# A change to a kernel

A Trainium2 kernel in Tile for eight cores. Each change is traced through the code before it is run; then its result is given, and at the end why.

## The inputs

From the reference program:

~~~python
D_MODEL = 1024
BATCH = 1
SEQ = 1024
DEPTH = 1
CTX_LEN = 256
GRID_W = 64
D_RNN = 1024
N_LRU_BLOCKS = 16
LRU_BLOCK = D_RNN // N_LRU_BLOCKS
CONV_W = 4
LRU_C = 8.0
N_HEADS = 16
HEAD_DIM = 64
D_NA = N_HEADS * HEAD_DIM
WIN_R = 8
WIN_C = 16
QBLK_C = 16
KBLK_C = 32
ROPE_BASE = 10000.0
N_EXPERTS = 16
D_EXPERT = 2048
EC_CAPACITY = 2
IN_SIZES = (D_RNN, D_RNN, D_NA, D_NA, D_NA, D_MODEL, D_MODEL)
N_IN = sum(IN_SIZES)
EPS = 1e-6
NEG_INF = -1e30
kernel_name = 'hybrid_rglru_natten_ecmoe_dit_layer'
_drawn_inputs = setup_float32
def setup_float32(seed: int = 0) -> dict:
    key = jax.random.key(0)
    ks = jax.random.split(key, 24)
    f32 = jnp.float32
    def nrm(k, shape, fan_in):
        return jax.random.normal(k, shape, f32) * (fan_in ** -0.5)
    def small(k, shape):
        return 0.02 * jax.random.normal(k, shape, f32)
    u = jax.random.uniform(ks[14], (DEPTH, 2, D_RNN), f32, minval=0.9, maxval=0.999)
    p = u ** (1.0 / LRU_C)
    lam = jnp.log(p) - jnp.log1p(-p)
    return {
        'x': jax.random.normal(ks[0], (BATCH, SEQ, D_MODEL), f32),
        'c': jax.random.normal(ks[1], (BATCH, D_MODEL), f32),
        'ctx': jax.random.normal(ks[2], (BATCH, CTX_LEN, D_MODEL), f32),
        'c_ctx': jax.random.normal(ks[3], (D_MODEL,), f32),
        'w_mod': nrm(ks[4], (DEPTH, D_MODEL, 6 * D_MODEL), D_MODEL),
        'b_mod': small(ks[5], (DEPTH, 6 * D_MODEL)),
        'w_in': nrm(ks[6], (DEPTH, D_MODEL, N_IN), D_MODEL),
        'b_in': small(ks[7], (DEPTH, N_IN)),
        'conv_w': nrm(ks[8], (DEPTH, CONV_W, D_RNN), CONV_W),
        'conv_b': small(ks[9], (DEPTH, D_RNN)),
        'lru_wa': nrm(ks[10], (DEPTH, 2, N_LRU_BLOCKS, LRU_BLOCK, LRU_BLOCK), LRU_BLOCK),
        'lru_ba': small(ks[11], (DEPTH, 2, D_RNN)),
        'lru_wi': nrm(ks[12], (DEPTH, 2, N_LRU_BLOCKS, LRU_BLOCK, LRU_BLOCK), LRU_BLOCK),
        'lru_bi': small(ks[13], (DEPTH, 2, D_RNN)),
        'lru_lambda': lam,
        'na_rpb': 0.1 * jax.random.normal(ks[15], (DEPTH, N_HEADS, 2 * WIN_R - 1, 2 * WIN_C - 1), f32),
        'w_proj_rnn': nrm(ks[16], (DEPTH, D_RNN, D_MODEL), D_RNN),
        'w_proj_na': nrm(ks[17], (DEPTH, D_NA, D_MODEL), D_NA),
        'w_out': nrm(ks[18], (DEPTH, D_MODEL, D_MODEL), D_MODEL),
        'w_router': nrm(ks[19], (DEPTH, D_MODEL, N_EXPERTS), D_MODEL),
        'w_exp_gate': nrm(ks[20], (DEPTH, N_EXPERTS, D_MODEL, D_EXPERT), D_MODEL),
        'w_exp_up': nrm(ks[21], (DEPTH, N_EXPERTS, D_MODEL, D_EXPERT), D_MODEL),
        'w_exp_down': nrm(ks[22], (DEPTH, N_EXPERTS, D_EXPERT, D_MODEL), D_EXPERT),
        'final_norm': 1.0 + small(ks[23], (D_MODEL,)),
    }
def setup_float32(seed=0):
    import zlib
    import numpy as np
    out = dict(_drawn_inputs(seed))
    spreads = {}
    factors = {'lru_ba': 22.211, 'lru_bi': 8.0, 'na_rpb': 23.407, 'final_norm': 8.725}
    for name, (base, spread) in spreads.items():
        noise = np.random.default_rng([zlib.crc32(name.encode()), seed]).standard_normal(out[name].shape)
        drawn = base * np.exp(spread * noise) if base else spread * noise
        out[name] = __import__('jax').numpy.asarray(drawn.astype(out[name].dtype))
    for name, factor in factors.items():
        out[name] = (out[name] * factor).astype(out[name].dtype)
    return out
def setup_inputs():
    return {k: jnp.asarray(v).astype(jnp.bfloat16) for k, v in setup_float32(0).items()}
~~~

## The kernel

This version passes the check below. Parts that the changes do not touch are left out, as marked.

~~~python
from contextlib import ExitStack
import ml_dtypes
import numpy as np
import concourse.bass as bass
from concourse import mybir
from concourse.kernels.custom_comms.mesh import (
    tile_mesh_allgather_device,
    tile_mesh_alltoall_device,
    tile_mesh_reducescatter_device,
)
F32 = mybir.dt.float32
BF16 = mybir.dt.bfloat16
# ... lines 13 to 16 left out
KS = (0, 8, 24, 32)
# ... lines 18 to 34 left out
def _tables():
    bf = ml_dtypes.bfloat16
    ident = np.eye(128, dtype=np.float32)
# ... lines 38 to 52 left out
    trig = np.concatenate([np.cos(ang), np.sin(ang)], axis=1).astype(bf)
# ... lines 54 to 58 left out
    for half in range(2):
        rr = r + 8 * half
        krr = kr + 4 * half
        rs = np.clip(rr - 4, 0, 8)
        rok = (krr[None, :] >= rs[:, None]) & (krr[None, :] < rs[:, None] + 8)
        for ty, j in ((0, 0), (1, 1), (2, 3)):
            cc = 16 * j + c
            cs = np.clip(cc - 8, 0, 48)
            kc = KS[j] + kk
            cok = (kc[None, :] >= cs[:, None]) & (kc[None, :] < cs[:, None] + 16)
            ok = rok[:, None, :, None] & cok[None, :, None, :]
            mask[:, half, ty] = np.where(ok, 0.0, -1e30).reshape(128, 12, 32)
    fcst = np.zeros((128, 1153), np.float32)
    fcst[:, 0:128] = ident
    fcst[:, 128:1152] = np.arange(1024)[None, :]
    fcst[:, 1152] = np.arange(128)
    return cst, trig, mask.reshape(128, 6 * 384).astype(bf), fcst
def kernel(tc, ins, outs):
    nc = tc.nc
    V, S, G, T, SP = nc.vector, nc.scalar, nc.gpsimd, nc.tensor, nc.sync
    pid = nc.partition_id()
# ... lines 80 to 84 left out
    identf_d = nc.inline_tensor(identf_np, name="identf_tab")
    rpb_d = nc.dram_tensor("rpb_pad", [1, 1088], BF16)
    tw_d = nc.dram_tensor("tw_scr", [16, 3 * 38 * 32], BF16)
    xg_d = nc.dram_tensor("xg_scr", [1024, 1024], BF16)
    def dump(name, ap):
        if DBG is not None:
            d = nc.dram_tensor("dbg_" + name, list(ap.shape), ap.dtype)
            SP.dma_start(d[:], ap)
    def mms(out_ap, pairs):
        n = len(pairs)
        for i, (l, r) in enumerate(pairs):
            T.matmul(out_ap, lhsT=l, rhs=r, start=(i == 0), stop=(i == n - 1))
    with (
# ... lines 98 to 103 stand in the diff
        def psM(shape, dt=F32, name="psM"):
            return PS.tile(shape, dt, name=name, tag="mm", bufs=3)
        def ps1(shape, dt=F32, name="ps1"):
            return PS.tile(shape, dt, name=name, tag="sm", bufs=1)
        def flat(ap):
            return ap.rearrange("p a b -> p (a b)")
        cnt = [0]
        def at(kb, shape, dt=BF16, name="t", bufs=None):
            cnt[0] += 1
            kw = {} if bufs is None else {"bufs": bufs, "tag": name}
            nm = f"{name}_{cnt[0]}" if bufs is None else name
            return M.tile(shape, dt, name=nm, offset=int(kb * 1024), **kw)
        SLOTS = [8 * i for i in range(8)] + [98 + 8 * i for i in range(5)] + [64 + 8 * i for i in range(4)]
# ... lines 117 to 119 left out
        ident = cst[:, 0:128]
        rotm = cst[:, 128:256]
        tri = cst[:, 256:384]
        prm = K.tile([128, 24], F32, name="prm")
# ... lines 124 to 132 left out
        if True:
# ... lines 134 to 136 left out
            win = at(84, [128, 8, 7, 128], name="win")
            xT = at(64, [128, 8, 1024], name="xT")
            cT = at(80, [128, 8, 256], name="cT")
            xraw = [at(98 + 2 * i, [128, 1024], name="xraw") for i in range(10)]
            wm = at(126, [128, 8, 6, 128], name="wm")
            wmv = ins["w_mod"][0].rearrange("(p j) (s n) -> p j s n", j=8, s=6)
            SP.dma_start(out=ccb[:, :, 0], in_=ins["c"][0].rearrange("(p j) -> p j", j=8))
            S.dma_start(out=ccb[:, :, 1], in_=ins["c_ctx"][:].rearrange("(p j) -> p j", j=8))
            for s in range(2):
                SP.dma_start(out=wm[:, :, s, :], in_=wmv[:, :, s, bass.ds(pid * 128, 128)])
            S.dma_start(
                out=prmm[:],
# ... lines 149 to 157 stand in the diff
            )
            G.dma_start(out=prmb[:, 7:11], in_=ins["conv_w"][0].rearrange("k p -> p k"))
            G.dma_start(out=prmb[:, 11:12], in_=ins["conv_b"][0].rearrange("(p o) -> p o", o=1))
            G.dma_start(out=prmb[:, 12:14], in_=ins["lru_ba"][0].rearrange("k p -> p k"))
            G.dma_start(out=prmb[:, 14:16], in_=ins["lru_bi"][0].rearrange("k p -> p k"))
            G.dma_start(out=prmb[:, 16:18], in_=ins["lru_lambda"][0].rearrange("k p -> p k"))
# ... lines 164 to 186 stand in the diff
                for hh in range(2):
                    wt[nm, hh] = slot(len(wt))
                    SP.dma_start(out=wt[nm, hh][:], in_=ins[nm][0].rearrange("(j p) n -> p j n", p=128)[:, :, 512 * hh:512 * hh + 512])
            SP.dma_start(out=wrt[:], in_=ins["w_router"][0].rearrange("(j p) e -> p j e", p=128))
            echunks = {}
            def eload(key, t_):
                e, part, a, b = key
                if part == "d":
                    src = ins["w_exp_down"][0, e].rearrange("(k p) d -> p k d", p=128)[:, 8 * b:8 * b + 8, 512 * a:512 * a + 512]
                else:
                    nm = "w_exp_gate" if part == "g" else "w_exp_up"
                    src = ins[nm][0, e].rearrange("(j p) f -> p j f", p=128)[:, :, 512 * a:512 * a + 512]
                SP.dma_start(out=t_[:], in_=src)
                echunks[key] = t_
            order = []
            for e in range(2):
                for q_ in range(4):
                    order += [(e, "g", q_, 0), (e, "u", q_, 0)]
                for dh in range(2):
                    order += [(e, "d", dh, 0), (e, "d", dh, 1)]
            CSLOT = [6, 7] + list(range(8, 17)) + list(range(0, 6)) + [6, 7] + list(range(8, 13))
            def loadc(lo, hi, tok=None):
                for n in range(lo, hi):
                    t_ = slot(CSLOT[n])
                    if tok is not None:
                        G.tensor_copy(out=t_[0:1, 0, 0:1], in_=tok)
                    eload(order[n], t_)
            loadc(0, 2)
            cth = K.tile([128, 16], F32, name="cth")
            ccf = ccb[:].rearrange("p j v -> p (j v)")
            S.activation(out=cth[:], in_=ccf, func=AF.Tanh, scale=0.5)
            V.scalar_tensor_tensor(out=cth[:], in0=cth[:], scalar=1.0, in1=ccf, op0=ALU.add, op1=ALU.mult)
            cs = K.tile([128, 8, 2], BF16, name="cs")
            V.tensor_scalar(out=cs[:].rearrange("p j v -> p (j v)"), in0=cth[:], scalar1=0.5, scalar2=None, op0=ALU.mult)
            V.tensor_copy(out=prm2[:], in_=prmm[:])
            mine1 = K.tile([128, 4], F32, name="mine1")
            pm = ps1([128, 4], name="pm")
            for s in range(2):
                mms(pm[:, 2 * s:2 * s + 2], [(wm[:, j, s, :], cs[:, j, :]) for j in range(8)])
            for s in range(2):
                S.activation(out=mine1[:, 2 * s:2 * s + 2], in_=pm[:, 2 * s:2 * s + 2], func=AF.Identity, bias=prm2[:, s:s + 1])
            tile_mesh_allgather_device(tc, mod1[:], mine1[:], "R p f -> S p R f", replica_groups=GROUPS)
# ... lines 229 to 236 stand in the diff
                    S.activation(out=junk[:], in_=xraw[i][:], func=AF.Square, accum_out=ss[:, i:i + 1])
                else:
                    V.tensor_tensor_reduce(
                        out=junk[:], in0=xraw[i][:], in1=xraw[i][:], scale=1.0, scalar=0.0,
                        op0=ALU.mult, op1=ALU.add, accum_out=ss[:, i:i + 1],
                    )
            def norm(i):
                if i % 2 == 0:
                    S.activation(out=sd[:, i:i + 2], in_=ss[:, i:i + 2], func=AF.Sqrt, scale=1.0 / 1024, bias=epst[:])
                    V.reciprocal(out=rs[:, i:i + 2], in_=sd[:, i:i + 2])
                xh = at(122, [128, 1024], name="xh", bufs=2)
                V.tensor_scalar(out=xh[:], in0=xraw[i][:], scalar1=rs[:, i:i + 1], scalar2=None, op0=ALU.mult)
                pt = psM([128, 8, 128], BF16, name="pt")
                for j in range(8):
                    T.transpose(pt[:, j, :], xh[:, j * 128:(j + 1) * 128], ident)
                dst = xT[:, :, i * 128:(i + 1) * 128] if i < 8 else cT[:, :, (i - 8) * 128:(i - 7) * 128]
                if i % 2 == 0:
                    V.tensor_copy(out=dst, in_=pt[:])
                else:
                    S.copy(out=dst, in_=pt[:])
            stat(0)
            stat(1)
            for g in range(5):
                if g < 4:
                    stat(2 * g + 2)
                    stat(2 * g + 3)
                norm(2 * g)
                norm(2 * g + 1)
            V.tensor_scalar(out=mod1[:, :, 2:4], in0=mod1[:, :, 2:4], scalar1=1.0, scalar2=None, op0=ALU.add)
            for j in range(8):
# ... lines 267 to 418 stand in the diff
            for b in range(2):
                T.transpose(pt[:, b, :], vcT[:, 128 * b:128 * b + 128], ident)
            S.copy(out=vcb[:], in_=pt[:])
            for rb in range(4):
                pt = psM([128, 4, 128], BF16, name="ptv")
# ... lines 424 to 436 stand in the diff
                tg = at(166, [128, 512], name="tg", bufs=1)
                S.activation(out=tg[:], in_=p[:], func=AF.Tanh, scale=0.5, bias=hbg[:, gi:gi + 1])
                G.tensor_scalar(
                    out=sg[:, 4 * c:4 * c + 4, 128 * gi:128 * gi + 128], in0=tg[:].rearrange("p (a b) -> p a b", b=128),
                    scalar1=0.5, scalar2=0.5, op0=ALU.mult, op1=ALU.add,
                )
            def scan(d):
                a_, th, o = gts[d, 2], gts[d, 3], gts[d, 0]
                if d == 0:
                    V.tensor_tensor_scan(out=o[:], data0=a_[:], data1=th[:], initial=0.0, op0=ALU.mult, op1=ALU.add)
                else:
                    V.tensor_tensor_scan(out=o[:, ::-1], data0=a_[:, ::-1], data1=th[:, ::-1], initial=0.0, op0=ALU.mult, op1=ALU.add)
            def yrnn_out():
                hs = gts[0, 2]
                G.tensor_tensor(out=hs[:, 0:1024], in0=gts[0, 0][:, 256:1280], in1=gts[1, 0][:, 0:1024], op=ALU.add)
                V.tensor_tensor(out=flat(yrnn[:]), in0=hs[:, 0:1024], in1=ygl[:], op=ALU.mult)
                tile_mesh_alltoall_device(tc, yrT[:], yrnn[:], replica_groups=GROUPS)
            st = {}
            def stA(it):
                half, j, h = it // 8, (it // 2) % 4, it % 2
                qv = qz[h][:, half, j].rearrange("p r c -> p (r c)")
                kv = kTr[:, 4 * half:4 * half + 12, KS[j]:KS[j] + 32]
                bt = bias[:, half, TY[j] * 2 + h, :]
                sc = psS("sc")
                T.matmul(sc[:, 0, 0:320], lhsT=qv, rhs=kv[:, 0:10, :], start=True, stop=False)
                T.matmul(sc[:, 1, 64:320], lhsT=qv, rhs=kcT[:], start=True, stop=True)
                T.matmul(sc[:, 1, 0:64], lhsT=qv, rhs=kv[:, 10:12, :], start=True, stop=False)
                T.matmul(sc[:, 0, 0:320], lhsT=ident, rhs=bt[:, 0:320], start=False, stop=True)
                T.matmul(sc[:, 1, 0:64], lhsT=ident, rhs=bt[:, 320:384], start=False, stop=True)
                nm = K.tile([128, 1], F32, name="nm", tag="nm", bufs=4)
                V.tensor_reduce(out=nm[:], in_=sc[:, :, 0:320], axis=AX.XY, op=ALU.max, negate=True)
                P = at(158, [128, 640], name="P", bufs=3)
                sm = K.tile([128, 1], F32, name="sm", tag="sm", bufs=4)
                S.activation(out=P[:].rearrange("p (a b) -> p a b", a=2), in_=sc[:, :, 0:320], func=AF.Exp, bias=nm[:], accum_out=sm[:])
                st[it] = [P, sm, None]
            def stB(it):
                P, sm, _ = st[it]
                pt = psM([128, 640], BF16, name="ptp")
# ... lines 475 to 481 stand in the diff
                st[it][2] = PT
            def stC(it):
                half, j, h = it // 8, (it // 2) % 4, it % 2
                _, sm, PT = st[it]
                ri = K.tile([128, 1], F32, name="ri", tag="ri", bufs=4)
                V.reciprocal(out=ri[:], in_=sm[:])
                if h == 0:
                    st["osb"] = at(157.5, [128, 128], name="osb", bufs=2)
                    st["po"] = ps1([128, 2, 64], name="po")
                osb, po = st["osb"], st["po"]
                pr = []
                for b in range(5):
                    vv = vb[:, half + b, j, 64 * h:64 * h + 64] if b < 3 else vcb[:, b - 3, 64 * h:64 * h + 64]
                    pr.append((PT[:, 128 * b:128 * b + 128], vv))
                mms(po[:, h], pr)
                V.tensor_scalar(out=osb[:, 64 * h:64 * h + 64], in0=po[:, h], scalar1=ri[:], scalar2=None, op0=ALU.mult)
                if h == 1:
                    pt = psM([128, 128], BF16, name="pto")
                    T.transpose(pt[:], osb[:], ident)
                    V.tensor_copy(out=ynr[:, 8 * half:8 * half + 8, 16 * j:16 * j + 16], in_=pt[:].rearrange("p (r c) -> p r c", c=16)[:, ::-1, ::-1])
            extra = {
                1: lambda: scan(0), 2: lambda: gate(0, 0), 3: lambda: scan(1), 4: lambda: gate(0, 1), 5: yrnn_out,
                7: lambda: gate(1, 0), 9: lambda: gate(1, 1), 10: lambda: loadc(2, 7),
                11: lambda: tile_mesh_alltoall_device(tc, sgT[:], sg[:], replica_groups=GROUPS),
            }
            for it in range(18):
                if it < 16:
                    stA(it)
                if 1 <= it <= 16:
                    stB(it - 1)
                if it >= 2:
                    stC(it - 2)
                if it in extra:
                    extra[it]()
            tile_mesh_alltoall_device(tc, ynT[:], yna[:], replica_groups=GROUPS)
        if True:
# ... lines 518 to 521 left out
            iota_p = identf[:, 1152:1153]
            SP.dma_start(out=xown[:], in_=ins["x"][0, bass.ds(pid * 128, 128), :])
            loadc(7, 11, ynT[0:1, 0, 0:1])
            SP.dma_start(out=identf[:], in_=identf_d[:])
            SP.dma_start(out=fnb[:], in_=ins["final_norm"][:].partition_broadcast(128))
# ... lines 527 to 530 left out
            for dst, s in ((g1b, 0), (g2b, 3)):
                pb = psS("pb")
                for r in range(8):
                    T.matmul(flat(pb[:])[:, 128 * r:128 * r + 128], lhsT=mod2b[:, r, s:s + 1].broadcast_to([128, 128]), rhs=ident, start=True, stop=True)
# ... lines 535 to 589 left out
            V.tensor_tensor(out=lg[:], in0=pl[:], in1=brt[:], op=ALU.add)
# ... lines 591 to 594 left out
            S.activation(out=ex[:], in_=lg[:], func=AF.Exp, bias=lm[:], accum_out=es[:])
# ... lines 596 to 598 left out
            V.tensor_scalar(out=flat(aff[:]), in0=ex[:], scalar1=er[:], scalar2=None, op0=ALU.mult)
            af = K.tile([128, 8, 2], F32, name="af")
            tile_mesh_alltoall_device(tc, af[:], aff[:], replica_groups=GROUPS)
            tile_mesh_allgather_device(tc, xg_d[:].rearrange("(r p) f -> r p f", p=128), xh[:], "R p f -> S R p f", replica_groups=GROUPS)
            loadc(11, 13, af[0:1, 0, 0:1])
            xeT = [at(159 + 2 * e, [128, 8, 128], name=f"xeT{e}") for e in range(2)]
            GT = at(163, [128, 2, 1024], name="GT")
# ... lines 606 to 610 left out
            abt, rkt = {}, {}
            def bcast(e):
                pb = psS("pabc")
                for r in range(8):
                    T.matmul(flat(pb[:])[:, 128 * r:128 * r + 128], lhsT=af[:, r, e:e + 1].broadcast_to([128, 128]), rhs=identf[:, 0:128], start=True, stop=True)
                ab = at(181, [128, 1024], F32, name="abc")
                S.copy(out=ab[:], in_=flat(pb[:]))
                abt[e] = ab
                rkt[e] = psS("rank")
            def compare(e, i):
                ab, rk = abt[e], rkt[e]
                C = at(185, [128, 1024], name="C", bufs=3)
                q_ = at(191, [128, 128], name="Q", bufs=2)
                a_i = af[:, i, e:e + 1]
                if i < 7:
                    V.tensor_scalar(out=C[:, 128 * (i + 1):], in0=ab[:, 128 * (i + 1):], scalar1=a_i, scalar2=None, op0=ALU.is_le)
                V.tensor_scalar(out=C[:, 0:128 * (i + 1)], in0=ab[:, 0:128 * (i + 1)], scalar1=a_i, scalar2=None, op0=ALU.is_lt)
                V.scalar_tensor_tensor(out=q_[:], in0=ab[:, 128 * i:128 * i + 128], scalar=a_i, in1=tri, op0=ALU.is_equal, op1=ALU.mult)
                def qmm():
                    T.matmul(flat(rk[:])[:, 128 * i:128 * i + 128], lhsT=ones[:], rhs=q_[:], start=False, stop=False)
                if i > 0:
                    qmm()
                for hh in range(2):
                    T.matmul(rk[:, hh, :], lhsT=ones[:], rhs=C[:, 512 * hh:512 * hh + 512], start=(i == 0), stop=(i == 7))
                if i == 0:
                    qmm()
            def pick(e):
                ab, rk = abt[e], rkt[e]
                dum = at(185, [128, 1024], name="C", bufs=3)
                V.scalar_tensor_tensor(out=dum[:], in0=flat(rk[:]), scalar=iota_p, in1=iota_t, op0=ALU.is_equal, op1=ALU.mult, accum_out=idxf[:, e:e + 1])
# ... lines 641 to 648 stand in the diff
                    T.transpose(pt[:, j, :], xe[:, 128 * j:128 * j + 128], ident)
                for j in range(8):
                    if j % 2 == 0:
                        S.activation(out=xeT[e][:, j, :], in_=pt[:, j, :], func=AF.Identity, scale=mod2[:, j, 2:3], bias=mod2[:, j, 1:2])
                    else:
                        V.tensor_scalar(out=xeT[e][:, j, :], in0=pt[:, j, :], scalar1=mod2[:, j, 2:3], scalar2=mod2[:, j, 1:2], op0=ALU.mult, op1=ALU.add)
            def ffn(e, q_, hid):
                pg = psM([128, 512], name="pg")
                pu = psM([128, 512], name="pu")
                for (pp, w) in ((pg, echunks[e, "g", q_, 0]), (pu, echunks[e, "u", q_, 0])):
                    for f in range(4):
                        mms(pp[:, 128 * f:128 * f + 128], [(w[:, j, 128 * f:128 * f + 128], xeT[e][:, j, :]) for j in range(8)])
                sl = at(175, [128, 512], F32, name="f5", bufs=3)
                S.activation(out=sl[:], in_=pg[:], func=AF.Silu)
                V.tensor_tensor(out=flat(hid[:, 4 * q_:4 * q_ + 4, :]), in0=pu[:], in1=sl[:], op=ALU.mult)
            def down(e, hh, hid):
                pd = psM([128, 512], name="pd")
                mms(pd[:], [(hid[:, k, :], echunks[e, "d", hh, k // 8][:, k % 8, :]) for k in range(16)])
                V.tensor_tensor(out=ye[:, e, 512 * hh:512 * hh + 512], in0=pd[:], in1=g2b[:, 512 * hh:512 * hh + 512], op=ALU.mult)
            def combine(hh):
                for i in range(8):
                    pc = psM([128, 512], name="pc")
                    mms(pc[:], [(GT[:, e, 128 * i:128 * i + 128], ye[:, e, 512 * hh:512 * hh + 512]) for e in range(2)])
                    if i % 2 == 0:
                        S.copy(out=mo[hh][:, i, :], in_=pc[:])
                    else:
                        V.tensor_copy(out=mo[hh][:, i, :], in_=pc[:])
                tile_mesh_reducescatter_device(tc, mred[hh][:], mo[hh][:], "R p S n -> S p n", replica_groups=GROUPS)
            bcast(0)
# ... lines 678 to 695 stand in the diff
            hid = at(167, [128, 16, 128], name="hid")
            for q_ in range(4):
                ffn(1, q_, hid)
            for hh in range(2):
                down(1, hh, hid)
                combine(hh)
            x2 = g1b
            for hh in range(2):
                hs_ = slice(512 * hh, 512 * hh + 512)
                V.tensor_tensor(out=x2[:, hs_], in0=x1[:, hs_], in1=mred[hh][:], op=ALU.add)
                half_sq(x2, hh, 2)
            r3 = rms_scale(2, "n3")
            fin = at(171, [128, 1024], name="fin")
            V.scalar_tensor_tensor(out=fin[:], in0=x2[:], scalar=r3[:], in1=fnb[:], op0=ALU.mult, op1=ALU.mult)
            fall = at(80, [128, 8, 1024], name="fall")
            tile_mesh_allgather_device(tc, fall[:], fin[:], "R p f -> S p R f", replica_groups=GROUPS)
            SP.dma_start(out=out[0].rearrange("(r p) d -> p r d", p=128), in_=fall[:])
~~~

## The check

Each version is built for the chip and then run in the instruction-level simulator with its race detector on. The run must end, and the outputs must be finite and agree with the reference within bounds. A version can fail by a data race, a semaphore race, a deadlock, NaN or inf, wrong values, a read of memory that it has not written, or a refusal by the build. The simulator fills memory that was never written with NaN and refuses most reads of bytes that still belong to an earlier tile. Tile gives a tile its slot at its first write; tiles of one tag take their slots in the order in which the code first writes them, while other ready work may be reordered; a deadlock over slots is found when the kernel is built.

## Change 1, to the kernel above

~~~diff
--- before.py
+++ after.py
@@ -98,6 +98,7 @@
         tc.sbuf_pool(name="keep", bufs=1) as K,
         tc.sbuf_pool(name="map", bufs=1) as M,
         tc.psum_pool(name="ps", bufs=1) as PS,
+        tc.manual_schedule(),
     ):
         def psS(name="psS"):
             return PS.tile([128, 2, 512], F32, name=name, tag="S", bufs=2)
@@ -149,9 +150,29 @@
                 in_=ins["b_mod"][0].rearrange("(s n) -> n s", s=6)[bass.ds(pid * 128, 128), :],
             )
             SP.dma_start(out=cst[:], in_=cst_d[:])
-            for i in range(10):
+            lw = at(142, [128, 4, 128], name="lw")
+            V.memset(lw[:], 0.0)
+            zrow = at(157.5, [1, 1088], name="zrow")
+            tw = at(159.75, [16, 3, 38, 32], name="tw")
+            V.memset(zrow[:], 0.0)
+            V.memset(tw[:, :, 0:4, :], 0.0)
+            V.memset(tw[:, :, 34:38, :], 0.0)
+            qz = [at(180 + 2 * h, [128, 2, 4, 8, 16], name=f"qz{h}") for h in range(2)]
+            V.memset(qz[0][64:128], 0.0)
+            V.memset(qz[1][0:64], 0.0)
+            epst = K.tile([128, 1], F32, name="epst")
+            V.memset(epst[:], 1e-6)
+            def xload(i):
                 src = ins["x"][0, i * 128:(i + 1) * 128, :] if i < 8 else ins["ctx"][0, (i - 8) * 128:(i - 7) * 128, :]
                 SP.dma_start(out=xraw[i][:], in_=src)
+            xload(0)
+            xload(1)
+            SP.dma_start(out=zrow[:, 64:64 + 930], in_=ins["na_rpb"][0].rearrange("(o h) r c -> o (h r c)", o=1))
+            for i in range(2, 8):
+                xload(i)
+            SP.dma_start(out=rpb_d[:], in_=zrow[:])
+            for i in range(8, 10):
+                xload(i)
             G.dma_start(
                 out=prmb[:, 0:7],
                 in_=ins["b_in"][0].rearrange("(s n) -> n s", s=7)[bass.ds(pid * 128, 128), :],
@@ -164,23 +185,33 @@
             winv = ins["w_in"][0].rearrange("(j p) (s n) -> p j s n", p=128, s=7)
             def wload(s):
                 SP.dma_start(out=win[:, :, s, :], in_=winv[:, :, s, bass.ds(pid * 128, 128)])
-            lw = at(142, [128, 4, 128], name="lw")
-            V.memset(lw[:], 0.0)
             wload(1)
             for g in range(2):
                 ps_ = slice(64 * g, 64 * g + 64)
                 SP.dma_start(out=lw[ps_, 0:2, 64 * g:64 * g + 64], in_=ins["lru_wa"][0, :, g].rearrange("d i j -> i d j"))
                 SP.dma_start(out=lw[ps_, 2:4, 64 * g:64 * g + 64], in_=ins["lru_wi"][0, :, g].rearrange("d i j -> i d j"))
-            for s in (3, 2):
-                wload(s)
+            wload(3)
+            for ty in range(3):
+                src = bass.AP(rpb_d, 64 + (0, -8, -16)[ty], [[1, 16], [31, 30], [1, 32]])
+                SP.dma_start(out=tw[:, ty, 4:34, :], in_=src)
+            for s in range(2, 6):
+                SP.dma_start(out=wm[:, :, s, :], in_=wmv[:, :, s, bass.ds(pid * 128, 128)])
+            wload(2)
             trig = at(138, [128, 2048], name="trig")
             SP.dma_start(out=trig[:], in_=trig_d[:])
+            SP.dma_start(out=tw_d[:], in_=tw[:].rearrange("p t h k -> p (t h k)"))
             wload(4)
-            for s in range(2, 6):
-                SP.dma_start(out=wm[:, :, s, :], in_=wmv[:, :, s, bass.ds(pid * 128, 128)])
             maskt = at(153, [128, 2, 3, 384], name="maskt")
             SP.dma_start(out=maskt[:].rearrange("p a b c -> p (a b c)"), in_=mask_d[:])
-            for s in (0, 5, 6):
+            wload(0)
+            bias = at(144, [128, 2, 6, 384], name="bias")
+            for half in range(2):
+                for ty in range(3):
+                    off = 1216 * ty + 32 * (4 if half == 0 else 0)
+                    for h in range(2):
+                        src = bass.AP(tw_d, off + 480 * h, [[32, 8], [3648, 16], [1, 384]])
+                        SP.dma_start(out=bias[:, half, 2 * ty + h, :], in_=src)
+            for s in (5, 6):
                 wload(s)
             wt = {}
             for nm in ("w_proj_rnn", "w_proj_na", "w_out"):
@@ -229,8 +260,6 @@
             ss = K.tile([128, 10], F32, name="ss")
             rs = K.tile([128, 10], F32, name="rs")
             sd = K.tile([128, 10], F32, name="sd")
-            epst = K.tile([128, 1], F32, name="epst")
-            V.memset(epst[:], 1e-6)
             def stat(i):
                 junk = at(118, [128, 1024], name="junk", bufs=2)
                 if i % 2 == 0:
@@ -267,152 +296,149 @@
                 V.tensor_scalar(out=xT[:, j, :], in0=xT[:, j, :], scalar1=mod1[:, j, 2:3], scalar2=mod1[:, j, 0:1], op0=ALU.mult, op1=ALU.add)
                 S.activation(out=cT[:, j, :], in_=cT[:, j, :], func=AF.Identity, scale=mod1[:, j, 3:4], bias=mod1[:, j, 1:2])
             V.tensor_copy(out=prm[:, 0:18], in_=prmb[:, 0:18])
+            def zmm(ps_ap, s, src, c0, n):
+                mms(ps_ap, [(win[:, j, s, :], src[:, j, c0:c0 + n]) for j in range(8)])
+            hb = K.tile([128, 4], F32, name="hb")
+            sp4 = K.tile([128, 2], F32, name="sp4")
+            nsp4 = K.tile([128, 2], F32, name="nsp4")
+            bq = K.tile([128, 1], F32, name="bq")
+            dg = at(143, [128, 4, 128], name="dg")
+            S.activation(out=sp4[:], in_=prm[:, 16:18], func=AF.Softplus, scale=-1.0)
+            V.tensor_scalar(out=hb[:], in0=prm[:, 12:16], scalar1=0.5, scalar2=None, op0=ALU.mult)
+            V.tensor_scalar(out=bq[:], in0=prm[:, 2:3], scalar1=0.125, scalar2=None, op0=ALU.mult)
+            for k in range(4):
+                V.tensor_scalar(out=dg[:, k, :], in0=ident, scalar1=prm[:, 7 + k:8 + k], scalar2=None, op0=ALU.mult)
+            xrm = at(98, [128, 1028], name="xrm")
+            xrc = at(100.5, [128, 260], name="xrc")
+            xc = at(101.5, [128, 1536], name="xc")
+            for t_, n in ((xrm, 1024), (xrc, 256)):
+                V.memset(t_[:, 0:2], 0.0)
+                V.memset(t_[:, n + 2:n + 4], 0.0)
+            kT = at(184, [128, 1024], name="kT")
+            kcT = at(186, [128, 256], name="kcT")
+            vT = at(173, [128, 1024], name="vT")
+            vcT = at(175, [128, 256], name="vcT")
+            yna = at(191, [128, 8, 128], name="yna")
+            ynr = flat(yna[:]).rearrange("p (r c) -> p r c", c=64)
+            kTr = kT[:].rearrange("p (r c) -> p r c", c=64)
+            sg = at(187, [128, 8, 256], name="sg")
+            hbg = K.tile([128, 2], F32, name="hbg")
+            V.tensor_scalar(out=hbg[:], in0=prm[:, 5:7], scalar1=0.5, scalar2=None, op0=ALU.mult)
+            yrnn = at(193, [128, 8, 128], name="yrnn")
+            gts = {}
+            def zev(s, src, c0, n, dst, scale=None, bias_=None):
+                p = psM([128, n], name="pz")
+                zmm(p[:], s, src, c0, n)
+                kw = {} if scale is None else {"scale": scale}
+                S.activation(out=dst, in_=p[:], func=AF.Identity, bias=prm[:, s:s + 1] if bias_ is None else bias_, **kw)
+            def qk_a(which, c):
+                nat = at(167, [128, 512], name="nat", bufs=2)
+                if which == 0:
+                    zev(2, xT, 512 * c, 512, nat[:], 0.125, bq[:])
+                else:
+                    zev(3, xT, 512 * c, 512, nat[:])
+                return nat
+            def qk_b(which, c, nat):
+                m1 = at(169, [128, 512], name="m1", bufs=2)
+                m2 = at(171, [128, 512], name="m2", bufs=2)
+                cs_ = slice(512 * c, 512 * c + 512)
+                p2 = psM([128, 512], name="prot")
+                T.matmul(p2[:], lhsT=rotm, rhs=nat[:], start=True, stop=True)
+                V.tensor_tensor(out=m1[:], in0=nat[:], in1=trig[:, cs_], op=ALU.mult)
+                V.tensor_tensor(out=m2[:], in0=p2[:], in1=trig[:, 1024 + 512 * c:1536 + 512 * c], op=ALU.mult)
+                if which == 0:
+                    for h in range(2):
+                        hp = slice(64 * h, 64 * h + 64)
+                        V.tensor_tensor(
+                            out=qz[h][hp, c, :, ::-1, ::-1], in0=m1[hp].rearrange("p (r j c) -> p j r c", j=4, c=16),
+                            in1=m2[hp].rearrange("p (r j c) -> p j r c", j=4, c=16), op=ALU.add,
+                        )
+                else:
+                    V.tensor_tensor(out=kT[:, cs_], in0=m1[:], in1=m2[:], op=ALU.add)
+            def conv(src, s0, d0, n):
+                p = psM([128, n], name="pconv")
+                mms(p[:], [(dg[:, k, :], src[:, s0 + k:s0 + k + n]) for k in range(4)])
+                V.tensor_scalar(out=xc[:, d0:d0 + n], in0=p[:], scalar1=prm[:, 11:12], scalar2=None, op0=ALU.add)
+            def lgate(gi, d):
+                g_ = at((110, 105)[gi], [128, 1280], F32 if gi == 0 else BF16, name=f"gt{gi}", bufs=2)
+                p = psS("pgate")
+                p2 = psM([128, 256], name="pgate2")
+                for c in range(2):
+                    T.matmul(p[:, c, :], lhsT=lw[:, gi * 2 + d, :], rhs=xc[:, 256 * d + 512 * c:256 * d + 512 * c + 512], start=True, stop=True)
+                T.matmul(p2[:], lhsT=lw[:, gi * 2 + d, :], rhs=xc[:, 256 * d + 1024:256 * d + 1280], start=True, stop=True)
+                S.activation(out=g_[:, 0:1024], in_=flat(p[:]), func=AF.Tanh, scale=0.5, bias=hb[:, gi * 2 + d:gi * 2 + d + 1])
+                S.activation(out=g_[:, 1024:1280], in_=p2[:], func=AF.Tanh, scale=0.5, bias=hb[:, gi * 2 + d:gi * 2 + d + 1])
+                gts[d, gi] = g_
+            def coef(d):
+                a_ = at(120, [128, 1280], F32, name="a_", bufs=2)
+                th = at(130, [128, 1280], name="th", bufs=2)
+                S.activation(out=a_[:], in_=gts[d, 0][:], func=AF.Exp, scale=nsp4[:, d:d + 1], bias=nsp4[:, d:d + 1])
+                S.activation(out=th[:], in_=gts[d, 0][:], func=AF.Tanh, scale=sp4[:, d:d + 1], bias=sp4[:, d:d + 1])
+                G.tensor_tensor(out=gts[d, 0][:], in0=a_[:], in1=a_[:], op=ALU.mult)
+                gts[d, 2], gts[d, 3] = a_, th
+            def igate(d):
+                V.scalar_tensor_tensor(out=gts[d, 1][:], in0=gts[d, 1][:], scalar=1.0, in1=xc[:, 256 * d:256 * d + 1280], op0=ALU.add, op1=ALU.mult)
+            zev(1, xT, 0, 512, xrm[:, 2:514])
+            zev(1, xT, 512, 512, xrm[:, 514:1026])
+            zev(1, cT, 0, 256, xrc[:, 2:258])
+            V.tensor_scalar(out=nsp4[:], in0=sp4[:], scalar1=-4.0, scalar2=None, op0=ALU.mult)
+            V.tensor_scalar(out=sp4[:], in0=sp4[:], scalar1=4.0, scalar2=None, op0=ALU.mult)
+            nat = qk_a(1, 0)
+            conv(xrc, 0, 0, 256)
+            conv(xrm, 0, 256, 512)
+            conv(xrm, 512, 768, 512)
+            V.tensor_copy(out=xc[:, 1280:1536], in_=xc[:, 0:256])
+            zev(3, cT, 0, 256, kcT[:])
+            qk_b(1, 0, nat)
+            lgate(0, 0)
+            lgate(1, 0)
             mine2 = K.tile([128, 4], F32, name="mine2")
             pm2 = ps1([128, 4], name="pm2")
             for q_, s in enumerate((2, 3, 4, 5)):
                 mms(pm2[:, q_:q_ + 1], [(wm[:, j, s, :], cs[:, j, 0:1]) for j in range(8)])
             V.tensor_tensor(out=mine2[:], in0=pm2[:], in1=prm2[:, 2:6], op=ALU.add)
             V.tensor_scalar(out=mine2[:, 2:3], in0=mine2[:, 2:3], scalar1=1.0, scalar2=None, op0=ALU.add)
-            zrow = at(157.5, [1, 1088], name="zrow")
-            G.memset(zrow[:], 0.0)
-            G.dma_start(out=zrow[:, 64:64 + 930], in_=ins["na_rpb"][0].rearrange("(o h) r c -> o (h r c)", o=1))
-            G.dma_start(out=rpb_d[:], in_=zrow[:])
-            tw = at(159.75, [16, 3, 38, 32], name="tw")
-            G.memset(tw[:, :, 0:4, :], 0.0)
-            G.memset(tw[:, :, 34:38, :], 0.0)
-            for ty in range(3):
-                src = bass.AP(rpb_d, 64 + (0, -8, -16)[ty], [[1, 16], [31, 30], [1, 32]])
-                G.dma_start(out=tw[:, ty, 4:34, :], in_=src)
-            G.dma_start(out=tw_d[:], in_=tw[:].rearrange("p t h k -> p (t h k)"))
-            bias = at(144, [128, 2, 6, 384], name="bias")
-            for half in range(2):
-                for ty in range(3):
-                    off = 1216 * ty + 32 * (4 if half == 0 else 0)
-                    for h in range(2):
-                        src = bass.AP(tw_d, off + 480 * h, [[32, 8], [3648, 16], [1, 384]])
-                        G.dma_start(out=bias[:, half, 2 * ty + h, :], in_=src)
+            nat = qk_a(1, 1)
+            coef(0)
+            igate(0)
+            qk_b(1, 1, nat)
+            lgate(0, 1)
+            lgate(1, 1)
+            nat = qk_a(0, 0)
+            coef(1)
             tile_mesh_allgather_device(tc, mod2[:], mine2[:], "R p f -> S p R f", replica_groups=GROUPS)
-            for half in range(2):
-                for ty in range(3):
-                    for h in range(2):
-                        G.tensor_tensor(
-                            out=bias[:, half, ty * 2 + h, :], in0=bias[:, half, ty * 2 + h, :],
-                            in1=maskt[:, half, ty, :], op=ALU.add,
-                        )
-            def zmm(ps_ap, s, src, c0, n):
-                mms(ps_ap, [(win[:, j, s, :], src[:, j, c0:c0 + n]) for j in range(8)])
-            hb = K.tile([128, 4], F32, name="hb")
-            V.tensor_scalar(out=hb[:], in0=prm[:, 12:16], scalar1=0.5, scalar2=None, op0=ALU.mult)
-            sp4 = K.tile([128, 2], F32, name="sp4")
-            nsp4 = K.tile([128, 2], F32, name="nsp4")
-            S.activation(out=sp4[:], in_=prm[:, 16:18], func=AF.Softplus, scale=-1.0)
-            V.tensor_scalar(out=nsp4[:], in0=sp4[:], scalar1=-4.0, scalar2=None, op0=ALU.mult)
-            V.tensor_scalar(out=sp4[:], in0=sp4[:], scalar1=4.0, scalar2=None, op0=ALU.mult)
-            dg = at(143, [128, 4, 128], name="dg")
-            for k in range(4):
-                V.tensor_scalar(out=dg[:, k, :], in0=ident, scalar1=prm[:, 7 + k:8 + k], scalar2=None, op0=ALU.mult)
-            bq = K.tile([128, 1], F32, name="bq")
-            V.tensor_scalar(out=bq[:], in0=prm[:, 2:3], scalar1=0.125, scalar2=None, op0=ALU.mult)
-            xrm = at(98, [128, 1028], name="xrm")
-            xrc = at(100.5, [128, 260], name="xrc")
-            for t_, n in ((xrm, 1024), (xrc, 256)):
-                V.memset(t_[:, 0:2], 0.0)
-                V.memset(t_[:, n + 2:n + 4], 0.0)
-            xc = at(101.5, [128, 1536], name="xc")
-            qz = [at(180 + 2 * h, [128, 2, 4, 8, 16], name=f"qz{h}") for h in range(2)]
-            kT = at(184, [128, 1024], name="kT")
-            kcT = at(186, [128, 256], name="kcT")
-            V.memset(qz[0][64:128], 0.0)
-            V.memset(qz[1][0:64], 0.0)
-            vT = at(173, [128, 1024], name="vT")
-            vcT = at(175, [128, 256], name="vcT")
-            def qk(which, c):
-                nat = at(167, [128, 512], name="nat", bufs=2)
-                m1 = at(169, [128, 512], name="m1", bufs=2)
-                m2 = at(171, [128, 512], name="m2", bufs=2)
-                cs_ = slice(512 * c, 512 * c + 512)
-                p = psM([128, 512])
-                zmm(p[:], 2 + which, xT, 512 * c, 512)
-                if which == 0:
-                    S.activation(out=nat[:], in_=p[:], func=AF.Identity, scale=0.125, bias=bq[:])
-                else:
-                    S.activation(out=nat[:], in_=p[:], func=AF.Identity, bias=prm[:, 3:4])
-                def rest():
-                    p2 = psM([128, 512])
-                    T.matmul(p2[:], lhsT=rotm, rhs=nat[:], start=True, stop=True)
-                    G.tensor_tensor(out=m1[:], in0=nat[:], in1=trig[:, cs_], op=ALU.mult)
-                    V.tensor_tensor(out=m2[:], in0=p2[:], in1=trig[:, 1024 + 512 * c:1536 + 512 * c], op=ALU.mult)
-                    if which == 0:
-                        for h in range(2):
-                            hp = slice(64 * h, 64 * h + 64)
-                            V.tensor_tensor(
-                                out=qz[h][hp, c, :, ::-1, ::-1], in0=m1[hp].rearrange("p (r j c) -> p j r c", j=4, c=16),
-                                in1=m2[hp].rearrange("p (r j c) -> p j r c", j=4, c=16), op=ALU.add,
-                            )
-                    else:
-                        V.tensor_tensor(out=kT[:, cs_], in0=m1[:], in1=m2[:], op=ALU.add)
-                return rest
-            for c in range(2):
-                p = psM([128, 512])
-                zmm(p[:], 1, xT, 512 * c, 512)
-                S.activation(out=xrm[:, 2 + 512 * c:514 + 512 * c], in_=p[:], func=AF.Identity, bias=prm[:, 1:2])
-            p = psM([128, 256])
-            zmm(p[:], 1, cT, 0, 256)
-            S.activation(out=xrc[:, 2:258], in_=p[:], func=AF.Identity, bias=prm[:, 1:2])
-            rk0 = qk(1, 0)
-            for (src, s0, d0, n) in ((xrc, 0, 0, 256), (xrm, 0, 256, 512), (xrm, 512, 768, 512)):
-                p = psM([128, 512])
-                mms(p[:, 0:n], [(dg[:, k, :], src[:, s0 + k:s0 + k + n]) for k in range(4)])
-                V.tensor_scalar(out=xc[:, d0:d0 + n], in0=p[:, 0:n], scalar1=prm[:, 11:12], scalar2=None, op0=ALU.add)
-            V.tensor_copy(out=xc[:, 1280:1536], in_=xc[:, 0:256])
-            rk0()
-            gts = {}
+            igate(1)
+            qk_b(0, 0, nat)
+            nat = qk_a(0, 1)
             for d in range(2):
-                rk = qk(1, 1) if d == 0 else qk(0, 0)
-                for gi in range(2):
-                    g_ = at((110, 105)[gi], [128, 1280], F32 if gi == 0 else BF16, name=f"gt{gi}", bufs=2)
-                    p = psS("pgate")
-                    for c in range(2):
-                        T.matmul(p[:, c, :], lhsT=lw[:, gi * 2 + d, :], rhs=xc[:, 256 * d + 512 * c:256 * d + 512 * c + 512], start=True, stop=True)
-                    S.activation(out=g_[:, 0:1024], in_=flat(p[:]), func=AF.Tanh, scale=0.5, bias=hb[:, gi * 2 + d:gi * 2 + d + 1])
-                    p = psM([128, 256])
-                    T.matmul(p[:], lhsT=lw[:, gi * 2 + d, :], rhs=xc[:, 256 * d + 1024:256 * d + 1280], start=True, stop=True)
-                    S.activation(out=g_[:, 1024:1280], in_=p[:], func=AF.Tanh, scale=0.5, bias=hb[:, gi * 2 + d:gi * 2 + d + 1])
-                    gts[d, gi] = g_
-                rk()
-                a_ = at(120, [128, 1280], F32, name="a_", bufs=2)
-                th = at(130, [128, 1280], name="th", bufs=2)
-                S.activation(out=a_[:], in_=gts[d, 0][:], func=AF.Exp, scale=nsp4[:, d:d + 1], bias=nsp4[:, d:d + 1])
-                S.activation(out=th[:], in_=gts[d, 0][:], func=AF.Tanh, scale=sp4[:, d:d + 1], bias=sp4[:, d:d + 1])
-                G.tensor_tensor(out=gts[d, 0][:], in0=a_[:], in1=a_[:], op=ALU.mult)
-                V.scalar_tensor_tensor(out=gts[d, 1][:], in0=gts[d, 1][:], scalar=1.0, in1=xc[:, 256 * d:256 * d + 1280], op0=ALU.add, op1=ALU.mult)
-                gts[d, 2], gts[d, 3] = a_, th
-            rq = qk(0, 1)
-            rq()
-            for d in range(2):
-                th = gts[d, 3]
-                V.scalar_tensor_tensor(out=th[:], in0=gts[d, 0][:], scalar=1.0, in1=th[:], op0=ALU.add, op1=ALU.mult)
-            for c in range(2):
-                p = psM([128, 512])
-                zmm(p[:], 4, xT, 512 * c, 512)
-                S.activation(out=vT[:, 512 * c:512 * c + 512], in_=p[:], func=AF.Identity, bias=prm[:, 4:5])
-            for s, dst in ((3, kcT), (4, vcT)):
-                p = psM([128, 256])
-                zmm(p[:], s, cT, 0, 256)
-                S.activation(out=dst[:], in_=p[:], func=AF.Identity, bias=prm[:, s:s + 1])
+                V.scalar_tensor_tensor(out=gts[d, 3][:], in0=gts[d, 0][:], scalar=1.0, in1=gts[d, 3][:], op0=ALU.add, op1=ALU.mult)
+            zev(4, xT, 0, 512, vT[:, 0:512])
+            qk_b(0, 1, nat)
+            zev(4, xT, 512, 512, vT[:, 512:1024])
+            zev(4, cT, 0, 256, vcT[:])
+            vTr = vT[:].rearrange("p (r c) -> p r c", c=64)
+            vw = at(176, [128, 4, 512], name="vw")
+            for rh in range(2):
+                for j in range(4):
+                    G.tensor_copy(
+                        out=vw[:, j, 256 * rh:256 * rh + 256].rearrange("p (r c) -> p r c", c=32),
+                        in_=vTr[:, 8 * rh:8 * rh + 8, KS[j]:KS[j] + 32],
+                    )
             for d in range(2):
                 S.activation(out=gts[d, 3][:], in_=gts[d, 3][:], func=AF.Sqrt, scale=0.25, bias=0.0)
-            vTr = vT[:].rearrange("p (r c) -> p r c", c=64)
-            vw = at(176, [128, 4, 512], name="vw")
-            for j in range(4):
-                G.tensor_copy(out=vw[:, j].rearrange("p (r c) -> p r c", c=32), in_=vTr[:, :, KS[j]:KS[j] + 32])
-            for d in range(2):
-                V.tensor_tensor(out=gts[d, 3][:], in0=gts[d, 3][:], in1=gts[d, 1][:], op=ALU.mult)
             ygl = at(136, [128, 1024], name="ygl")
             p = psS("pyg")
             for c in range(2):
                 zmm(p[:, c, :], 0, xT, 512 * c, 512)
             S.activation(out=ygl[:], in_=flat(p[:]), func=AF.Gelu_apprx_tanh, bias=prm[:, 0:1])
+            for half in range(2):
+                for ty in range(3):
+                    V.tensor_tensor(
+                        out=bias[:, half, ty * 2:ty * 2 + 2, :], in0=bias[:, half, ty * 2:ty * 2 + 2, :],
+                        in1=maskt[:, half, ty:ty + 1, :].broadcast_to([128, 2, 384]), op=ALU.add,
+                    )
+            for d in range(2):
+                V.tensor_tensor(out=gts[d, 3][:], in0=gts[d, 3][:], in1=gts[d, 1][:], op=ALU.mult)
             vb = at(153, [128, 4, 4, 128], name="vb")
             vcb = at(157, [128, 2, 128], name="vcb")
             pt = psM([128, 2, 128], BF16, name="ptc")
@@ -424,13 +450,6 @@
                 for j in range(4):
                     T.transpose(pt[:, j, :], vw[:, j, 128 * rb:128 * rb + 128], ident)
                 S.copy(out=vb[:, rb], in_=pt[:])
-            yna = at(191, [128, 8, 128], name="yna")
-            ynr = flat(yna[:]).rearrange("p (r c) -> p r c", c=64)
-            kTr = kT[:].rearrange("p (r c) -> p r c", c=64)
-            sg = at(187, [128, 8, 256], name="sg")
-            hbg = K.tile([128, 2], F32, name="hbg")
-            V.tensor_scalar(out=hbg[:], in0=prm[:, 5:7], scalar1=0.5, scalar2=None, op0=ALU.mult)
-            yrnn = at(193, [128, 8, 128], name="yrnn")
             def gate(gi, c):
                 p = psM([128, 512])
                 zmm(p[:], 5 + gi, xT, 512 * c, 512)
@@ -475,7 +494,7 @@
                 for b in range(5):
                     T.transpose(pt[:, 128 * b:128 * b + 128], P[:, 128 * b:128 * b + 128], ident)
                 PT = at(161.75, [128, 640], name="PT", bufs=3)
-                if it % 2 == 0:
+                if it % 4 == 0:
                     V.tensor_copy(out=PT[:], in_=pt[:])
                 else:
                     S.copy(out=PT[:], in_=pt[:])
@@ -641,8 +660,9 @@
                 V.tensor_copy(out=idxu[e][:], in_=idxf[:, e:e + 1])
                 xe = at(192, [128, 1024], name="xe")
                 G.indirect_dma_start(xe[:], None, xg_d[:], bass.IndirectOffsetOnAxis(ap=idxu[e][:], axis=0))
-                V.scalar_tensor_tensor(out=GT[:, e], in0=flat(rk[:]), scalar=iota_p, in1=ab[:], op0=ALU.is_equal, op1=ALU.mult)
                 return xe
+            def gates_of(e):
+                V.scalar_tensor_tensor(out=GT[:, e], in0=flat(rkt[e][:]), scalar=iota_p, in1=abt[e][:], op0=ALU.is_equal, op1=ALU.mult)
             def dispatch(e, xe):
                 pt = psM([128, 8, 128], BF16, name="ptxe")
                 for j in range(8):
@@ -678,18 +698,20 @@
             for i in range(8):
                 compare(0, i)
             xe0 = pick(0)
+            gates_of(0)
             loadc(13, 17, xe0[0:1, 0:1])
             dispatch(0, xe0)
             hid = at(167, [128, 16, 128], name="hid")
             bcast(1)
             for q_ in range(4):
                 ffn(0, q_, hid)
-                loadc(17 + 2 * q_, min(19 + 2 * q_, 24))
                 if q_ < 3:
                     for i in range(3 * q_, min(8, 3 * q_ + 3)):
                         compare(1, i)
                 else:
                     xe1 = pick(1)
+                    gates_of(1)
+                    loadc(17, 24, xe1[0:1, 0:1])
             down(0, 0, hid)
             dispatch(1, xe1)
             down(0, 1, hid)
~~~

### Trace

1. The hunks in order.
   - (a) `tc.manual_schedule()` joins the `with` list.
   - (b) Memsets of `lw`, `zrow`, `tw`, `qz`, `epst` move up, to VectorE where they were on GpSimd. The `zrow` load and `rpb_d` store go to the SP queue among the `xload` calls.
   - (c) The SP loads are reordered; the `tw`, `tw_d` and `bias` DMAs move from GpSimd to SP.
   - (d) `epst` is dropped from its old place.
   - (e) The projection section is rewritten: `zev`, `qk_a`, `qk_b`, `conv`, `lgate`, `coef`, `igate`; `m1` and the mask add go to VectorE; `vw` copies are split by `rh`; `mine2` moves.
   - (f) Late definitions of `yna`, `sg`, `hbg`, `yrnn` are removed, since they now stand earlier.
   - (g) `it % 2` becomes `it % 4` in `stB`.
   - (h) `gates_of` is split from `pick`.
   - (i) `loadc(17, 24, xe1[0:1, 0:1])` replaces the stepwise loads.

2. Hunk (a). Read as keeping the written order per engine, it raises a question: does any tile get its first write before an overlapping earlier tile has its last access in the text? That would be a slot deadlock if the last access stands behind that first write, in its engine's order or through what other engines wait for. The map in KiB is:
   - `xraw` 98–118, `junk` 118–122, `xh` 122–126, `wm` 126–138, `trig` 138–142, `lw` 142–143, `dg` 143–144;
   - `bias` 144–153 (2·6·384·2 = 9216 B), `maskt` 153–157.5, `zrow` 157.5–159.625, `tw` 159.75–166.875;
   - `nat` 167–169, `m1` 169–171, `m2` 171–173, `vT` 173–175, `vcT` 175–175.5, `vw` 176–180, `qz` 180–184, `kT` 184–186, `kcT` 186–186.5, `sg` 187–191, `yna` 191–193, `yrnn` 193–195.

   The early tiles of (b) and (c) are mutually disjoint.

3. Overlaps with later first writes.
   - `xrm`, `xrc`, `xc` (98–104.5) and the gates (105–120) lie on `xraw` and `junk`, whose last accesses are in `stat` and `norm`, earlier in the text.
   - `a_` has two buffers, 120–125 and 125–130, and `th` 130–135; both reach into `wm`. The last `wm` read is `mms(pm2[:, q_:q_ + 1], ...)`, which precedes `coef(0)`. Had `mine2` stayed after `coef`, this would cycle; here it does not.
   - `ygl` 136–138 comes after it too.
   - `vb` and `vcb` (153–157.5) lie on `maskt`; the bias adds stand above `pt = psM([128, 2, 128], BF16, name="ptc")` and its copies.
   - `osb`, `P`, `PT` and `tg` lie on `zrow` and `tw`, last read by the `rpb_d` and `tw_d` stores.

   No cycle among these.

4. Ring tags in written order. `mm` has 3 slots: each `pz`, `prot`, `pconv` and `pgate2` is evacuated before the next is written in the text. `S` has 2: `pgate` four times, `pyg`, then `sc`, each read at once. `sm` in PSUM has 1: `pm`, `pm2`, then `po`; `po` is opened at h=0 and finished at h=1, with no other `ps1` between. `nat` has 2 slots and at most one is pending. The SBUF `sm` tag has 4 slots; `sm` lives from `stA(it)` to `stC(it)`, two trips later, so 3 live. `P` and `PT` hold 2 of 3. Closed.

5. Are the table bytes all written before the table chain reads them? `V.memset(zrow[:], 0.0)` covers all 1088, then 930 values go to 64–993, then `SP.dma_start(out=rpb_d[:], in_=zrow[:])`. `tw` rows 0–3 and 34–37 are memset and rows 4–33 loaded for each of three `ty`; only then comes the store to `tw_d`. The highest index read from `rpb_d` is 64+15+29·31+31 = 1009 < 1088. For `tw_d` the largest `off` is 2432+128 = 2560; adding 480, 7·32, 15·3648 and 383 gives 58367, the last of 16·3648 = 58368 elements. In bounds.

6. Same queue does not order DRAM write against read: the Trainium skill's DMA page says two DMAs through one queue are unordered without a completion wait. Who supplies it? No explicit wait is printed, so Tile's access tracking must. The same kernel writes `xg_d` through the allgather and reads it by `indirect_dma_start`, also with no explicit wait, so DRAM handles are tracked there. `bass.AP(rpb_d, ...)` carries the handle. The new chain is one queue instead of another, with the same named handles. Some uncertainty remains, but nothing in the move removes the tracked handle.

7. Is SP legal for these copies? All are bf16 to bf16 with no accumulate or transpose, so HWDGE may do them. The bias source is 8×16×384 for a 128×384 destination: equal element counts, partition from dim 0. Descriptors are a few hundred, far below 65,535 per engine. An SP stall on this chain cannot cycle: for its data it depends only on early VectorE memsets and on prior SP DMAs.

8. New projection code, by value. `zev(2, xT, 512 * c, 512, nat[:], 0.125, bq[:])` gives 0.125·z + 0.125·b, as before; `win` index 3 is K and 4 is V, matching `2 + which`. `nsp4` is taken from `sp4` before `sp4` is multiplied by 4, and both precede `coef(0)`. `lgate(gi, d)` is called (0,0), (1,0), (0,1), (1,1), storing `gts[d, gi]`; `coef(d)` then reads `gts[d, 0]` and `igate(d)` reads `gts[d, 1]`, both set. The squared `a_` overwrites `gts[d, 0]` after the Tanh that reads it. The VectorE product (g0+1)·th, Sqrt and the multiply by `gts[d, 1]` keep their order.

9. `qk_b`: `nat` is reassigned only after its earlier value was passed in, in all four cases: (1,0), (1,1), (0,0), (0,1). `m1` on VectorE has `nat` and `trig` in SBUF, both from partition 0; the `qz` adds take `m1[hp]` and `m2[hp]` from the same start partition, so the two-quadrant hazard does not arise. `qz` halves not written here were zeroed early: `qz[0][64:128]` and `qz[1][0:64]`.

10. `vw`: for rh=0, rows 0–7 go to columns 0–255; for rh=1, rows 8–15 to 256–511. The union equals the old copy. GpSimd touches only SBUF.

11. Mask add: `maskt[:, half, ty:ty + 1, :]` is [128,1,384], broadcast to [128,2,384], matching `bias[:, half, ty * 2:ty * 2 + 2, :]`. All 12 slabs are covered by 2·3·2, before `stA(0)`. The in-place output equals in0 exactly. Closed.

12. (h): both `pick` calls are followed at once by `gates_of`, so `GT[:, e]` is written at the old point. `bcast(1)` overwrites 181–185 and reuses an `S` slot only after `gates_of(0)`.

13. (i): indices 17,18 use slots 6,7 (expert 0's g0,u0) and 19–23 use slots 8–12 (g1,u1,g2,u2,g3). The load stands after `ffn(0, 3, hid)`, so all those reads are above it. `xe1` is filled by the indirect DMA before `G.tensor_copy(..., in_=tok)`. Keys 17 and 18 are first needed in `ffn(1, 2)` and `ffn(1, 3)`, later. `loadc` covers 17..23, the whole list. (g) only picks the copying engine; both may read PSUM.

14. `loadc(2, 7)` at it=10 covers 98–138; the last users (`hs`, `ygl`, gates) end in `yrnn_out` at it=5. Offsets in the left-out lines (`mo`, `x1`, `yrT`, and any tile near 180) are not visible, so written order there is unproved.

15. Forecast: no failing place was found. The riskiest new access is `a_`/`th` over `wm`, closed by the `pm2` matmuls standing before `coef(0)`. What remains is strict order across unseen lines. A pass is expected.

Verdict before the run: it passes the check (chance of passing: 79 in 100).

### Result

The version passed the check.

## Why change 1 passed

A near version deadlocked:

~~~text
concourse.bass_interp.DeadlockException: Deadlock detected!
Tile th_569 (needed by I-571, InstActivation from kernel.py::376) is waiting for a slot of tag 'th' (without tag= or offset=, a tile's tag is its name) of pool 'map' (bufs=2); live tiles on the bytes of that tag's free slots: wm_14_139.
If tiles on the same bytes must be live at the same time, give one of them other bytes, for example with offset= or a larger ring window.
Core 0, ins I-572, InstTensorTensor from kernel.py::377 deadlocked waiting for instruction I-571, InstActivation from kernel.py::376 to complete in instruction I-572
[cut]
~~~

From that version to this one:

~~~diff
--- before.py
+++ after.py
@@ -393,4 +393,10 @@
             lgate(0, 0)
             lgate(1, 0)
+            mine2 = K.tile([128, 4], F32, name="mine2")
+            pm2 = ps1([128, 4], name="pm2")
+            for q_, s in enumerate((2, 3, 4, 5)):
+                mms(pm2[:, q_:q_ + 1], [(wm[:, j, s, :], cs[:, j, 0:1]) for j in range(8)])
+            V.tensor_tensor(out=mine2[:], in0=pm2[:], in1=prm2[:, 2:6], op=ALU.add)
+            V.tensor_scalar(out=mine2[:, 2:3], in0=mine2[:, 2:3], scalar1=1.0, scalar2=None, op0=ALU.add)
             nat = qk_a(1, 1)
             coef(0)
@@ -401,4 +407,5 @@
             nat = qk_a(0, 0)
             coef(1)
+            tile_mesh_allgather_device(tc, mod2[:], mine2[:], "R p f -> S p R f", replica_groups=GROUPS)
             igate(1)
             qk_b(0, 0, nat)
@@ -431,11 +438,4 @@
                         in1=maskt[:, half, ty:ty + 1, :].broadcast_to([128, 2, 384]), op=ALU.add,
                     )
-            mine2 = K.tile([128, 4], F32, name="mine2")
-            pm2 = ps1([128, 4], name="pm2")
-            for q_, s in enumerate((2, 3, 4, 5)):
-                mms(pm2[:, q_:q_ + 1], [(wm[:, j, s, :], cs[:, j, 0:1]) for j in range(8)])
-            V.tensor_tensor(out=mine2[:], in0=pm2[:], in1=prm2[:, 2:6], op=ALU.add)
-            V.tensor_scalar(out=mine2[:, 2:3], in0=mine2[:, 2:3], scalar1=1.0, scalar2=None, op0=ALU.add)
-            tile_mesh_allgather_device(tc, mod2[:], mine2[:], "R p f -> S p R f", replica_groups=GROUPS)
             for d in range(2):
                 V.tensor_tensor(out=gts[d, 3][:], in0=gts[d, 3][:], in1=gts[d, 1][:], op=ALU.mult)
~~~

The easiest place to break is `th` over `wm`. `wm` takes 126–138 KiB (8·6·128·2 = 12288 bytes). In `coef`, `th` has two buffers of 2.5 KiB, 130–135, and the second `a_` buffer, 125–130, also reaches into `wm`. The first `a_` buffer, 120–125, does not.

The rule that decides it comes from the check's text and the message: a tile gets its slot at its first write, and that write waits while another tile is live on the same bytes. `wm` stays live until its last read, `mms(pm2[:, q_:q_ + 1], [(wm[:, j, s, :], ...)])`. In this version that stands after `lgate(1, 0)` and before `coef(0)`.

The near version put the same block after the bias adds, below both `coef` calls. Its message says `th_569`, needed by I-571 (InstActivation), waits for tag `th` with `wm_14_139` live. I-572, an InstTensorTensor, waits for I-571; it is likely the GpSimd square that overwrites the `gts[d, 0]` that the Tanh reads.

With `tc.manual_schedule()` in written order, the loop likely closes through ScalarE. Later PSUM evacuations queue behind I-571, so TensorE cannot reach the `pm2` matmuls that would free `wm`. The message does not name that part.

On a chip. No chip run of this version is shown, and a pass in the simulator leaves that open.

The trace in hindsight. The forecast was right. Step 3 decided it: it placed `a_` and `th` over `wm`, found the `pm2` matmuls before `coef(0)`, and said that the later position "would cycle", which the near version's run confirms. One phrase there is false: "Had `mine2` stayed after `coef`". In the kernel before the change the `mine2` block already stood ahead of the gate loop, so it did not start out after it.

Step 8 has a slip too: "matching `2 + which`" covers only Q and K, since `which` is 0 or 1; V's index 4 is written out as a literal before and after the change, so nothing turns on it.

Step 6 inferred DRAM tracking, step 2 read `tc.manual_schedule()` as keeping the written order, and step 14 left the left-out lines unproved. The pass settles, for the simulator, that the `rpb_d` and `tw_d` chain is ordered and that the unseen offsets make no deadlock.

To carry over. When a kernel is put under `tc.manual_schedule()` and its blocks are reordered, list the tiles placed on the same bytes and check that the last access of the old one (here the `pm2` matmuls on `wm`) stands in the text before the first write of the new one (`th`, the second `a_`).
